# A change to a kernel

A Trainium2 kernel in Tile. Each change is traced through the code before it is run; then its result is given, and at the end why.

## The inputs

From the reference program:

~~~python
D_MODEL = 1024
BATCH = 1
SEQ = 256
DEPTH = 2
MLA_HEADS = 8
MLA_NOPE = 64
MLA_ROPE = 32
MLA_QK = MLA_NOPE + MLA_ROPE
MLA_V = 64
MLA_Q_RANK = 384
MLA_KV_RANK = 256
ROPE_BASE = 10000.0
Q_BLOCK = 128
GLA_HEADS = 4
GLA_DK = 64
GLA_DV = 128
GLA_GATE_RANK = 16
GLA_TAU = 16.0
GLA_CHUNK = 64
S5_CH = 512
S5_GROUP = 16
S5_GROUPS = S5_CH // S5_GROUP
S5_STATE = 64
S5_DT_MIN = 0.001
S5_DT_MAX = 0.1
N_BRANCH = 3
BRANCH_W = 512
D_FF = 4 * D_MODEL
EPS = 1e-6
IN_SIZES = (MLA_Q_RANK, MLA_KV_RANK, MLA_ROPE,
            GLA_HEADS * GLA_DK, GLA_HEADS * GLA_DK, GLA_HEADS * GLA_DV, GLA_GATE_RANK, GLA_HEADS * GLA_DV,
            S5_CH,
            N_BRANCH * D_MODEL)
D_IN = sum(IN_SIZES)
DEPTH_2 = 1
HEAD_DIM = 64
HEADS_PER_GROUP = 8
DILATED_GROUPS = ((128, 1), (512, 4), (2048, 16))
N_GROUPS = len(DILATED_GROUPS)
N_ATTN_HEADS = N_GROUPS * HEADS_PER_GROUP
ATTN_W = N_ATTN_HEADS * HEAD_DIM
ATTN_OUT_W = HEADS_PER_GROUP * HEAD_DIM
BLOCK = 128
RMS_EPS = 1e-6
def setup_inputs(seed=0):
    out = dict(first_inputs(seed))
    for name, value in second_inputs(seed + 1).items():
        if name != "x":
            out[name + "_2"] = value
    return out
def setup_inputs(seed=0):
    import zlib
    import numpy as np
    out = dict(_drawn_inputs(seed))
    spreads = {}
    factors = {'mla_q_norm_g': 8.0,
     'mla_kv_norm_g': 8.0,
     'mla_q_head_g': 8.0,
     'mla_k_head_g': 8.0,
     'gla_b_gate': 2.752,
     'gla_out_g': 5.876,
     's5_lam_re': 64.0,
     's5_b_re': 3.423,
     's5_b_im': 3.375,
     's5_c_re': 3.444,
     's5_c_im': 3.448,
     's5_b_glu': 48.772,
     'gate_b': 8.0,
     'rel_bias_table_2': 8.005,
     'b_glu_2': 18.075,
     'b_dw_2': 9.731,
     'b_conv_ln_2': 18.719,
     'b_conv_out_2': 12.407,
     'g_post_ffn_2': 8.524,
     'g_pre_mix_2': 6.216,
     'g_conv_ln_2': 6.663,
     'g_post_mix_2': 7.252}
    for name, (base, spread) in spreads.items():
        noise = np.random.default_rng([zlib.crc32(name.encode()), seed]).standard_normal(out[name].shape)
        drawn = base * np.exp(spread * noise) if base else spread * noise
        out[name] = __import__('jax').numpy.asarray(drawn.astype(out[name].dtype))
    for name, factor in factors.items():
        out[name] = (out[name] * factor).astype(out[name].dtype)
    return out
~~~

## The kernel

This version passes the check below. Parts that the changes do not touch are left out, as marked.

~~~python
import math
from contextlib import ExitStack
import numpy as np
import concourse.bass as bass
import concourse.tile as tile
from concourse import mybir
from concourse._compat import with_exitstack
F32 = mybir.dt.float32
F32R = mybir.dt.float32r
U32 = mybir.dt.uint32
AF = mybir.ActivationFunctionType
OP = mybir.AluOpType
AX = mybir.AxisListType
P = 128
S = 256
D = 1024
EPS = 1e-6
NEG = -1e30
BIG = 3.0e38
PI = math.pi
# ... lines 21 to 24 left out
TWO_PI_LO = 2.0 * math.pi - 6.28125
GELU_C = math.sqrt(2.0 / math.pi)
# ... lines 27 to 34 left out
def _pp_cols():
    cols, n = {}, 0
    for l in range(2):
        for name, w in _PP1:
            cols[name, l] = (n, n + w)
            n += w
    for name, w in _PP2:
        cols[name] = (n, n + w)
        n += w
    return cols, n
PP_COLS, PP_N = _pp_cols()
_CST = [("ident", 128), ("ones", 128), ("cmask", 256), ("gmask", 128), ("reset", 256), ("iota", 64),
        ("cos", 32), ("sin", 32)]
CST_COLS = {}
# ... lines 49 to 53 left out
def f_blocks(w, l, c0, nk, n=1):
    return [(w, l, k, c0 + P * j, c0 + P * (j + 1)) for j in range(n) for k in range(nk)]
def t_blocks(w, l, ks, c0, c1):
    return [(w, l, k, c0, c1) for k in ks]
# ... lines 58 to 60 left out
        out += [("w_in", l, k, C_GLR, C_GLR + 16), (None, 16), ("w_in", l, k, C_KPE, C_KPE + 32)]
    return out
def blk_w(b):
    return b[1] if b[0] is None else b[4] - b[3]
class Plan:
# ... lines 66 to 71 stand in the diff
        self.items.append((blocks, fn))
    def do(self, fn):
        self.items.append((None, fn))
    def step(self, gen, n=1, pri=0):
# ... lines 76 to 88 left out
    def units(self):
        return [b for b, _ in self.items if b is not None]
# ... lines 91 to 104 left out
def make(k, tc, ins, out, dbg=None):
    nc = tc.nc
    plan = Plan()
    k.nc, k.tc = nc, tc
    plan.tc = tc
    def split(H, L, src, scale=None):
        if scale is None:
            nc.scalar.activation(H, src, AF.Copy)
            nc.vector.tensor_sub(L, src, H)
        else:
            nc.scalar.activation(H, src, AF.Copy, scale=scale)
            nc.vector.scalar_tensor_tensor(L, src, scale, H.bitcast(F32), op0=OP.mult, op1=OP.subtract)
    def mm_f(ps, H, L, aH, aL, nk, off=0, m=P):
        for i in range(nk):
            w = slice((off + i) * m, (off + i + 1) * m)
            nc.tensor.matmul(ps, H[:, w], aH[:, i, :], start=(i == 0), stop=False)
            nc.tensor.matmul(ps, H[:, w], aL[:, i, :], start=False, stop=False)
            nc.tensor.matmul(ps, L[:, w], aH[:, i, :], start=False, stop=(i == nk - 1))
    def mm_t(ps, aH, aL, ki, t, H, L, cols, start, stop):
# ... lines 124 to 130 stand in the diff
        o = sm(n, f"rsq{n}") if out is None else out
        nc.gpsimd.tensor_tensor(o, m, k.mhalf[:, 0:1].to_broadcast([P, n]), op=OP.pow)
        return o
    def mm_tile():
        return k.ps_mm.tile([P, 512], F32, tag="mm", name="mm")
    def acc_tile():
        return k.ps_acc.tile([P, 512], F32, tag="acc", name="acc")
# ... lines 138 to 141 left out
    def t2(name="t2", shape=(P, 512), dt=F32):
        return k.main.tile(list(shape), dt, tag="t2", name=name)
    def t1(name="t1", shape=(P, 256), dt=F32):
        return k.main.tile(list(shape), dt, tag="t1", name=name)
    def behind(first, second):
        tc.add_manual_dep(second.ins, first.ins.name,
                          mybir.DependencyInfo(mybir.DependencyClass.Sync, mybir.DependencyReason.DATA))
    def dump(name, ap):
        if dbg is not None and name in dbg:
            nc.sync.dma_start(dbg[name], ap)
    def dump_x(name):
        if dbg is not None and name in dbg:
            for t in range(2):
                nc.sync.dma_start(dbg[name][:, t, :], k.xt[t])
    k.__dict__.update(split=split, mm_f=mm_f, mm_t=mm_t, sm=sm, rsq=rsq, mm_tile=mm_tile,
                      behind=behind, acc_tile=acc_tile, tr_tile=tr_tile, t4=t4, t2=t2, t1=t1, dump=dump, dump_x=dump_x)
    return plan
def norm_rs(k, ss, eps=EPS * D):
    m = k.sm(1, "nm")
    k.nc.vector.tensor_scalar(m, ss[:, 0:1], ss[:, 1:2], eps, op0=OP.add, op1=OP.add)
    return k.rsq(m, 1)
def transpose_half(k, t, q, src, g, dst):
    nc = k.nc
    ts = slice(t * P, (t + 1) * P)
    ps = {"m": k.mm_tile, "a": k.acc_tile, "t": k.tr_tile}[NT[2 * t + q]]()
    for j in range(4):
        c = q * 4 + j
        nc.tensor.transpose(ps[:, j * P:(j + 1) * P], src[:, c * P:(c + 1) * P], k.ident)
    H, L, i = dst(4 * q)
    if g is None:
        k.split(H[:, i:i + 4, ts], L[:, i:i + 4, ts], ps.rearrange("p (c n) -> p c n", c=4))
    else:
        for j in range(4):
            k.split(H[:, i + j, ts], L[:, i + j, ts], ps[:, j * P:(j + 1) * P], g[:, 4 * q + j:4 * q + j + 1])
def sumsq(k, src_half, ss, h):
    junk = k.nrm.tile([P, 512], F32, tag="junk", name="junk")
    k.nc.scalar.activation(junk, src_half, AF.Square, accum_out=ss[:, h:h + 1])
def raw_pair(k):
# ... lines 180 to 182 left out
def pair_of(h):
    return lambda c: (h[0], h[1], c)
def x_half(t, h, k):
    return k.xt[t][:, h * 512:(h + 1) * 512]
def residual_raw(k, t, accs, scale, g, dst):
    nc = k.nc
    with k.tc.high_priority(PRI_N):
        for h in range(2):
            xs = x_half(t, h, k)
            if scale is None:
# ... lines 193 to 195 left out
            transpose_half(k, t, h, k.xt[t], g, dst)
def token_ss(k, t):
    ss = k.sm(2, f"ss{t}")
    for h in range(2):
        sumsq(k, x_half(t, h, k), ss, h)
    return ss
def norm_full(k, t, rsn, ss, gb, dst):
    nc = k.nc
    rs = norm_rs(k, ss)
    nc.vector.tensor_scalar(rsn[:, t:t + 1], rs, math.sqrt(D), None, op0=OP.mult)
    xn = k.nrm.tile([P, D], F32, tag="xn", name="xn")
    nc.vector.scalar_tensor_tensor(xn, k.xt[t], rsn[:, t:t + 1], gb, op0=OP.mult, op1=OP.mult)
    for q in range(2):
        transpose_half(k, t, q, xn, None, dst)
def row_tile(k, i, name):
    gb = k.t4(name)
    k.nc.sync.dma_start(gb, k.ins["rows"][i:i + 1, :].partition_broadcast(P))
    return gb
def post_residual(k, t, accs, gb, eps=EPS * D):
    nc = k.nc
    ss = k.sm(2, "ssp")
# ... lines 217 to 220 left out
    sumsq(k, accs[0], ss, 0)
    scaled(0)
    sumsq(k, accs[1], ss, 1)
    rs = norm_rs(k, ss, eps)
    scaled(1)
    for h in range(2):
        xs = x_half(t, h, k)
        nc.vector.scalar_tensor_tensor(xs, ag[h], rs, xs, op0=OP.mult, op1=OP.add)
        yield h, slice(h * 512, (h + 1) * 512), xs
def spill_x(k, t):
    k.nc.sync.dma_start(k.xd[t], k.xt[t])
def full_norm(k, st, row, h):
    gb = row_tile(k, row, "gnorm")
    st.rsn = k.small.tile([P, 2], F32, tag="rsn", name="rsn")
    for t in range(2):
        norm_full(k, t, st.rsn, token_ss(k, t), gb, pair_of(h))
    st.hrs = k.small.tile([P, 2], F32, tag="hrs", name="hrs")
    k.nc.vector.tensor_scalar(st.hrs, st.rsn, 0.5, None, op0=OP.mult)
def load_x(k, src):
    k.xt = []
    for t in range(2):
        x = k.t4(f"x{t}")
        k.nc.sync.dma_start(x, src[t])
        k.xt.append(x)
def new_h(k):
    hH = k.act.tile([P, 8, S], F32R, tag="hH", name="hH")
    hL = k.act.tile([P, 8, S], F32R, tag="hL", name="hL")
    return hH, hL
def s5_setup(k, l, st):
    nc = k.nc
    pp = k.pp
    sp = k.s5p
    lre, lim, ldt = pp("lre", l), pp("lim", l), pp("ldt", l)
    def v(name):
        return sp.tile([P, 16], F32, tag=name, name=name)
    def raw(name, i):
        t = k.t2(name, (P, 32, 16))
        nc.sync.dma_start(t.rearrange("p a i -> p (a i)"), k.ins["s5p"][l, :, i * 512:(i + 1) * 512])
        return t
    st.c, st.cs = raw("s5c", 2), raw("s5cs", 3)
    b, bs = raw("s5b", 0), raw("s5bs", 1)
# ... lines 262 to 272 left out
    st.f, st.r, st.ET, st.F = f, r, {}, {}
# ... lines 274 to 308 left out
    st.EL = sp.tile([P, 2, 4, 16, 2], F32, tag="EL", name="EL")
    for c in range(2):
        nc.scalar.activation(st.EL[:, 0, :, :, c], LR, AF.Copy)
        nc.scalar.activation(st.EL[:, 1, :, :, c], LI, AF.Copy, scale=(-1.0, 1.0)[c])
    for x, c in ((st.c, 1), (st.cs, 0)):
        xv = x.rearrange("p (j c) i -> p c j i", c=2)[:, c]
        nc.scalar.activation(xv, xv, AF.Copy, scale=-1.0)
    st.b, st.bs = b, bs
# ... lines 317 to 321 left out
    for c in range(2):
        nc.scalar.activation(bs.rearrange("p (j c) i -> p c j i", c=2)[:, c],
                             b.rearrange("p (j c) i -> p c j i", c=2)[:, 1 - c], AF.Copy)
# ... lines 325 to 336 left out
def s5_expand(k, dst, src):
    for g in range(2):
        rows, cols = slice(64 * g, 64 * g + 64), slice(16 * g, 16 * g + 16)
# ... lines 340 to 355 left out
        ps = pts[hq]
# ... lines 357 to 360 left out
    st.F[ct] = s5_powers(k, st, "s5f", 4, st.c, st.cs, ct, OP.subtract)
# ... lines 362 to 364 left out
    ps = k.tr_tile()
# ... lines 366 to 398 left out
    st.Sn = k.t4("Sn", (P, 16, 64))
    nc.scalar.activation(st.Sn, rm, AF.Sin, scale=-TWO_PI_DN)
    nc.scalar.activation(ph, rm, AF.Sin, scale=PI)
    nc.scalar.activation(ph, ph, AF.Square)
    nc.scalar.activation(ph, ph, AF.Copy, scale=-2.0, bias=1.0)
    st.C = ph
    nc.vector.tensor_tensor(rm, bcm(k.reset[:, 0:64], 16), bcl(r4, 64), op=OP.mult)
    st.D = rm
# ... lines 407 to 410 left out
    ps = k.tr_tile()
# ... lines 412 to 417 left out
    ps = k.acc_tile()
# ... lines 419 to 447 left out
    ps = k.acc_tile()
# ... lines 449 to 470 left out
    st.y = k.t4("s5y", (P, 4, S))
# ... lines 472 to 484 left out
    st.g2 = k.t4("s5g2", (P, 4, S))
    nc.vector.scalar_tensor_tensor(st.g2, w, 1.0, y, op0=OP.add, op1=OP.mult)
    st.gH = k.t4("s5gH", (P, 4, S), F32R)
    st.gL = k.t4("s5gL", (P, 4, S), F32R)
    k.split(st.gH, st.gL, st.g2, 0.5)
    st.oH = k.t4("s5oH", (P, 4, S), F32R)
    st.oL = k.t4("s5oL", (P, 4, S), F32R)
def s5_glu_tile(k, l, st, n, H, L, off):
    nc = k.nc
    ps = k.mm_tile()
# ... lines 495 to 500 left out
def gla(k, l, st):
    nc = k.nc
    pp = k.pp
    bg = pp("bgate", l)
    ps = k.acc_tile()
# ... lines 506 to 534 left out
    ps = k.tr_tile()
    for tt in range(2):
# ... lines 537 to 542 left out
        ps = k.acc_tile()
        psv = ps.rearrange("p (a b c) -> p a b c", a=2, b=2)
        rows = slice(64 * par, 64 * par + 64)
        for tt in range(2):
# ... lines 547 to 549 left out
        for tt in range(2):
# ... lines 551 to 572 left out
    st.goH = k.t4("goH", (P, 4, S), F32R)
    st.goL = k.t4("goL", (P, 4, S), F32R)
# ... lines 575 to 581 left out
        for tt, T, half in todo:
# ... lines 583 to 586 left out
        for tt, T, half in todo:
# ... lines 588 to 592 left out
    for tt in range(2):
        ss = k.sm(4, "gss")
# ... lines 595 to 614 left out
    ps = k.tr_tile()
# ... lines 616 to 623 left out
    st.rs = k.small.tile([P, 4], F32, tag="mla_rs", name="mla_rs")
    k.rsq(m, 4, st.rs)
    st.rs2 = k.small.tile([P, 4], F32, tag="mla_rs2", name="mla_rs2")
# ... lines 627 to 629 left out
    ps = k.tr_tile()
# ... lines 631 to 634 left out
    st.ssk = k.sm(2, "ssk")
# ... lines 636 to 638 left out
    st.kr = k.small.tile([P, 2, 32], F32, tag="kr", name="kr", bufs=1)
# ... lines 640 to 646 left out
def rope_tables(k, l, st):
    nc = k.nc
    st.gA, st.gB = [], []
    cos, sin = k.cos.rearrange("p (t c) -> p t c", t=2), k.sin.rearrange("p (t c) -> p t c", t=2)
    for i, nm in enumerate(("qrow", "krow")):
        g = k.pp(nm, l)
        gA = k.small.tile([P, 2, 32], F32, tag=f"gA{i}", name=f"gA{i}", bufs=1)
        gB = k.small.tile([P, 2, 32], F32, tag=f"gB{i}", name=f"gB{i}", bufs=1)
# ... lines 655 to 661 left out
def mla_q_evac(k, l, st, t, ps):
# ... lines 663 to 666 left out
    ss = k.sm(4, "qss")
    nc.vector.tensor_reduce(ss, sq, axis=AX.X, op=OP.add)
    nc.vector.tensor_scalar(ss, ss, st.rs2[:, t:t + 1], 1.0 / 96, op0=OP.mult, op1=OP.mult)
    nc.vector.tensor_scalar(ss, ss, EPS, None, op0=OP.add)
    rh = k.rsq(ss, 4)
# ... lines 672 to 674 left out
    ra = k.small.tile([P, 4, 32], F32, tag="ropea", name="ropea", bufs=1)
    rb = k.small.tile([P, 4, 32], F32, tag="ropeb", name="ropeb")
    gA, gB = st.gA[0][:, t], st.gB[0][:, t]
    nc.vector.tensor_tensor(ra, qn[:, :, 64:96], bcm(gA, 4), op=OP.mult)
    nc.vector.tensor_tensor(rb[:, :, 0:16], qn[:, :, 80:96], bcm(gB[:, 0:16], 4), op=OP.mult)
    nc.vector.tensor_tensor(rb[:, :, 16:32], qn[:, :, 64:80], bcm(gB[:, 16:32], 4), op=OP.mult)
    nc.vector.tensor_add(qn[:, :, 64:96], ra, rb)
    return qn
def mla_kv_evac(k, l, st, t, ps, v):
# ... lines 684 to 687 left out
    ss = k.sm(4, "kss")
    nc.vector.tensor_reduce(ss, sq, axis=AX.X, op=OP.add)
    nc.vector.tensor_scalar(ss, ss, st.rs2[:, 2 + t:3 + t], st.ssk[:, t:t + 1], op0=OP.mult, op1=OP.add)
    nc.vector.tensor_scalar(ss, ss, 1.0 / 96, EPS, op0=OP.mult, op1=OP.add)
    rh = k.rsq(ss, 4)
# ... lines 693 to 696 left out
    st.made = nc.vector.tensor_tensor(kn[:, :, 64:96], bcm(st.kr[:, t], 4), bcl(rh, 32), op=OP.mult)
    nc.scalar.activation(v, psv[:, :, 64:128], AF.Copy, scale=st.rs[:, 2 + t:3 + t])
    return kn
def mla_attn(k, l, st, hf):
# ... lines 701 to 706 left out
    def turn_qk(pr):
        pts = [k.tr_tile(), k.acc_tile()]
        for ps, src in zip(pts, (st.qn[hf], st.kn[hf])):
            for hh in hs:
                for t in range(2):
                    k.behind(made, nc.tensor.transpose(ps[0:96, (2 * hh + t) * P:(2 * hh + t + 1) * P],
                                                       src[t][:, 2 * pr + hh, :], k.ident))
        qk[pr] = []
        for ps, g in zip(pts, ("qhg", "khg")):
            dst = k.t2("mla_T", (P, 2, S))
            nc.scalar.activation(dst[0:96].rearrange("p a b -> p (a b)"), ps[0:96], AF.Copy,
                                 scale=k.pp(g, l)[0:96, :])
            qk[pr].append(dst)
    def scores(pr):
        qT, kT = qk.pop(pr)
        pss = [k.acc_tile() for _ in hs]
# ... lines 723 to 742 left out
    def turn_p(pr):
        pts = [k.tr_tile(), k.acc_tile()]
# ... lines 745 to 749 left out
        for hh in hs:
            pTs[pr].append(k.t2("mla_pT"))
            last[pr] = nc.scalar.activation(pTs[pr][hh][:, 0:384], pts[hh][:, 0:384], AF.Copy)
    def values(pr):
        pos[pr] = k.acc_tile()
# ... lines 755 to 759 left out
    def evac(pr):
        k.split(st.moH[:, 2 * hf + pr], st.moL[:, 2 * hf + pr], pos[pr][:, 0:S])
# ... lines 762 to 775 left out
    evac(0)
# ... lines 777 to 783 left out
    evac(1)
    yield
class TAcc:
    def __init__(self, k, n, hold=None):
        self.k, self.n, self.hold = k, n, HOLD if hold is None else hold
        self.accs = [[k.acc_tile() for _ in range(2)] for _ in range(2)]
        self.held = []
    def mm(self, u, t, aH, aL, ki, H, L, hs=(0, 1)):
        for h in hs:
            self.k.mm_t(self.accs[t][h], aH, aL, ki, t, H, L, slice(h * 512, (h + 1) * 512),
                        u == 0, u == self.n - 1)
    def unit(self, u, aH, aL, ki, H, L):
        self.mm(u, 0, aH, aL, ki, H, L)
        if u < self.n - self.hold:
            self.mm(u, 1, aH, aL, ki, H, L)
        else:
            self.held.append((u, 1, aH, aL, ki, H, L))
    def finish(self):
        for h in range(2):
# ... lines 803 to 809 stand in the diff
        def run(H, L):
            if u == 0:
                box["ps"] = [k.acc_tile(), k.acc_tile()]
            for j in range(2):
                aH, aL, i = src()(2 * u + j)
                k.mm_t(box["ps"][0], aH, aL, i, 0, H, L, slice(512 * j, 512 * j + 512),
                       u == 0 and j == 0, u == 3 and j == 1)
            held.append((u, H, L))
            if u == 3:
                evac(0, box["ps"][0])
                for uu, HH, LL in held:
                    for j in range(2):
                        aH, aL, i = src()(2 * uu + j)
                        k.mm_t(box["ps"][1], aH, aL, i, 1, HH, LL, slice(512 * j, 512 * j + 512),
                               uu == 0 and j == 0, uu == 3 and j == 1)
                evac(1, box["ps"][1])
        return run
# ... lines 827 to 834 stand in the diff
        H, L = k.t4("fH4", (P, 4, S), F32R), k.t4("fL4", (P, 4, S), F32R)
        for n in range(4):
            hid[n] = (H[:, n:n + 1], L[:, n:n + 1])
        hid["4"] = H, L
    H, L = hid["4"]
    ts = slice(t * P, (t + 1) * P)
    ps = k.tr_tile()
# ... lines 842 to 847 stand in the diff
        k.mm_f(ps[:, :S], H, L, st.hH, st.hL, nk)
        with k.tc.high_priority(PRI_E):
            evac(ps)
    plan.unit(blocks, run)
def plan_layer(k, plan, l, st, st_next, row_next):
    nc = k.nc
    def gv_evac(t, ps):
        if t == 0:
            st.gv = k.t4("gv", (P, 2, 512))
        nc.scalar.activation(st.gv[:, t], ps, AF.Copy, scale=st.rsn[:, t:t + 1])
# ... lines 858 to 864 stand in the diff
        th = k.t2("grth")
        nc.scalar.activation(th, ps, AF.Tanh, scale=st.hrs[:, t:t + 1])
        nc.vector.scalar_tensor_tensor(st.sr[:, t], th, 1.0, ps, op0=OP.add, op1=OP.mult)
    t_cols(k, plan, st, "gr", "w_in", l, C_GR, gr_evac, lambda: st.raw, gains)
    def su_evac(n):
        def run(ps):
            if n == 0:
                st.su = k.t4("su", (P, 4, 4, 64))
            nc.scalar.activation(st.su[:, n], ps[:, :S].rearrange("p (n s) -> p s n", s=4), AF.Copy)
        return run
    def kg_evac(ps):
        st.kg = k.t1("kg")
        nc.scalar.activation(st.kg[0:64], ps[0:64, :S], AF.Copy)
    def gqk_evac(name, n, scale):
        def run(ps):
            if n == 0:
                setattr(st, name, k.t2(name, (P, 2, S)))
            nc.scalar.activation(getattr(st, name)[:, n], ps[:, :S], AF.Copy, scale=scale)
        return run
    def lat_evac(name, gname, n):
        def run(ps):
            H = k.main.tile([P, 1, S], F32R, tag="lat", name=name + "H")
            L = k.main.tile([P, 1, S], F32R, tag="lat", name=name + "L")
            k.split(H[:, 0], L[:, 0], ps[:, :S], k.pp(gname, l)[:, n:n + 1])
# ... lines 889 to 894 left out
    st.gt = {}
    st.cqH, st.cqL, st.cqsq, st.ckvH, st.ckvL, st.ckvsq = {}, {}, {}, {}, {}, {}
    def gate_evac(b, n):
        def evac(ps):
# ... lines 899 to 901 left out
            nc.scalar.activation(st.gt[b, n // 2][:, n % 2], ps[:, :S], AF.Tanh, scale=0.5,
                                 bias=k.pp("gateb", l)[:, i:i + 1])
        return evac
    st.mrg = {}
    st.mH, st.mL = {}, {}
    order = []
    def br(b, n2):
        w, src = (("w_br_mla", "mo"), ("w_br_gla", "go"), ("w_br_s5", "o"))[b]
# ... lines 910 to 912 left out
        def run(H, L):
            aH, aL = getattr(st, src + "H"), getattr(st, src + "L")
            ps = k.mm_tile()
            for j in range(2):
                k.mm_f(ps[:, j * S:(j + 1) * S], H, L, aH, aL, 4, 4 * j)
# ... lines 918 to 925 left out
            if mode == 2:
                mH = k.t2("mH", (P, 2, S), F32R)
                mL = k.t2("mL", (P, 2, S), F32R)
                k.split(mH, mL, m, 0.5)
# ... lines 930 to 937 left out
    def uq(hf):
        def first(H, L):
# ... lines 940 to 943 left out
            st.qps = [k.acc_tile(), k.acc_tile()]
# ... lines 945 to 954 left out
    def ukv(hf):
        def run(H, L):
            st.kn[hf] = []
            for t in range(2):
                ps = k.acc_tile()
# ... lines 960 to 963 left out
    st.qn, st.kn = {}, {}
    fns = {"glu": glu, "uq": uq, "ukv": ukv}
    def cols(name, c0, evac):
        def emit(n):
            f_unit(k, plan, st, f_blocks("w_in", l, c0 + n * P, 8), evac(n))
        fns[name] = emit
    cols("su", C_SU, su_evac)
    cols("gq", C_GQ, lambda n: gqk_evac("gq", n, 0.125))
    cols("gk", C_GK, lambda n: gqk_evac("gk", n, 1.0))
    cols("cq", C_CQ, lambda n: lat_evac("cq", "qg", n))
    cols("ckv", C_CKV, lambda n: lat_evac("ckv", "kvg", n))
    def kg(n):
        def run(H, L):
            ps = k.mm_tile()
            k.mm_f(ps[0:64, :S], H, L, st.hH, st.hL, 8, m=64)
# ... lines 979 to 981 left out
    for b in range(3):
        cols(f"g{b}_", C_GT + b * D, lambda n, b=b: gate_evac(b, n))
# ... lines 984 to 986 left out
    for tok in SCHED[l].split():
# ... lines 988 to 994 left out
    box = {}
    def wout(n):
        def run(H, L):
            if n == 0:
                box["a"] = TAcc(k, 8)
                load_x(k, k.ins["x"].rearrange("(t p) d -> t p d", p=P) if l == 0 else k.xd)
            box["a"].unit(n, st.mH.pop(n), st.mL.pop(n), 0, H, L)
        plan.unit(t_blocks("w_out", l, (n,), 0, D), run)
    for n2 in range(4):
        br((set(range(3)) - set(order[:2])).pop(), n2)
# ... lines 1005 to 1009 left out
    def norm2():
        a = box["a"]
        h = new_h(k)
        g = k.pp("n2g", l)
        residual_raw(k, 0, a.accs[0], None, g, pair_of(h))
        a.finish()
        residual_raw(k, 1, a.accs[1], None, g, pair_of(h))
        st.hH, st.hL = h
        st.r2 = k.small.tile([P, 2], F32, tag="r2", name="r2")
        for t in range(2):
            ss = token_ss(k, t)
# ... lines 1021 to 1036 left out
    def ff1(n):
        def evac(ps):
# ... lines 1039 to 1041 left out
            hH = k.t1("fH", (P, 1, S), F32R)
            hL = k.t1("fL", (P, 1, S), F32R)
# ... lines 1044 to 1046 left out
    def ff2(n):
        def run(H, L):
            if n == 0:
                box["f"] = TAcc(k, 32)
            hH, hL = hid.pop(n)
# ... lines 1052 to 1057 left out
    nxt = 0
# ... lines 1059 to 1073 left out
        nx.raw = raw_pair(k)
# ... lines 1075 to 1080 left out
        nx.hH, nx.hL = h
# ... lines 1082 to 1084 left out
    st.hb = k.small.tile([P, 4], F32, tag="hb", name="hb")
# ... lines 1086 to 1093 left out
    st.cv = k.main.tile([P, 8, S], F32, tag="cv", name="cv")
# ... lines 1095 to 1123 left out
def tok_bcast(k, v):
    nc = k.nc
    ps = k.acc_tile()
    for t in range(2):
        dg = k.small.tile([P, P], F32, tag="diag", name="diag", bufs=1)
        nc.vector.tensor_scalar(dg, k.ident, v[:, t:t + 1], None, op0=OP.mult)
        nc.tensor.matmul(ps[:, t * P:(t + 1) * P], k.ones, dg, start=True, stop=True)
    return ps
# ... lines 1132 to 1137 left out
    ps = k.tr_tile()
# ... lines 1139 to 1144 left out
def conv_ln(k, st):
    nc = k.nc
    cv = [st.cv[:, 4 * i:4 * i + 4] for i in range(2)]
    ps = chan_sum(k, cv, True)
# ... lines 1149 to 1156 left out
    ps = chan_sum(k, sq, False)
# ... lines 1158 to 1161 left out
    rb = tok_bcast(k, rs)[:, :S]
    yield
    st.cH = [k.t4("cH", (P, 4, S), F32R) for _ in range(2)]
    st.cL = [k.t4("cL", (P, 4, S), F32R) for _ in range(2)]
    for h, c in enumerate(cv):
        nc.vector.tensor_tensor(c, c, bcm(rb, 4), op=OP.mult)
# ... lines 1168 to 1181 left out
    ps = k.tr_tile()
# ... lines 1183 to 1188 left out
def attn2(k, st, sp):
# ... lines 1190 to 1203 left out
        ps = [k.acc_tile() for _ in hs]
# ... lines 1205 to 1214 left out
    for i in hs:
# ... lines 1216 to 1222 left out
        for b, cs in enumerate(blocks):
            scaled = nc.scalar.activation(s[i][:, :, cs], s[i][:, :, cs], AF.Copy, scale=sm[:, b:b + 1])
        yield
    pTs, last = {}, {}
    def turn(g):
        pTs[g] = []
        pts = [k.tr_tile(), k.acc_tile()]
# ... lines 1230 to 1233 left out
        for i in hs:
            pTs[g].append(k.t2("pT2"))
            last[g] = nc.scalar.activation(pTs[g][i][:, 0:384].rearrange("p (b c) -> p b c", b=3)[:, :, ::-1],
                                           pts[i][:, 0:384].rearrange("p (b c) -> p b c", b=3), AF.Copy)
# ... lines 1238 to 1247 left out
    po = k.acc_tile()
# ... lines 1249 to 1257 left out
    k.split(st.aoH[:, sp], st.aoL[:, sp], po[:, 0:S])
    yield
def plan_second(k, plan, st):
    nc = k.nc
    Q0, K0, V0, A0, G0, ZA, ZC = 0, 1536, 3072, 4608, 5632, 6656, 7680
    st.v2, st.q, st.k, st.u = {}, {}, {}, {}
    def gains(u):
        return [k.pp("gpre")[:, i:i + 1] for i in (2 * u, 2 * u + 1)]
    def v_cols(g):
        def evac(t, ps):
            if t == 0:
                st.v2[g] = k.t4(f"v2_{g}", (P, 2, 512))
            if g < RAW_V:
                nc.scalar.activation(st.v2[g][:, t], ps, AF.Copy, scale=st.rsn[:, t:t + 1])
            else:
                nc.scalar.activation(st.v2[g][:, t], ps, AF.Copy)
        if g < RAW_V:
            t_cols(k, plan, st, "v", "w_in_2", 0, V0 + 512 * g, evac, lambda: st.raw, gains)
        else:
            t_cols(k, plan, st, "v", "w_in_2", 0, V0 + 512 * g, evac, lambda: pair_of((st.hH, st.hL)))
    def glu_a(i):
        def evac(ps):
            st.ga = k.t1("ga")
            nc.scalar.activation(st.ga, ps[:, :S], AF.Identity, bias=k.pp("bglua")[:, i:i + 1])
        f_unit(k, plan, st, f_blocks("w_in_2", 0, A0 + i * P, 8), evac)
    def glu_gate(i):
        def evac(ps):
            th = k.t1("g2th")
            nc.scalar.activation(th, ps[:, :S], AF.Tanh, scale=0.5, bias=k.pp("bglug")[:, i:i + 1])
# ... lines 1287 to 1290 left out
        f_unit(k, plan, st, f_blocks("w_in_2", 0, G0 + i * P, 8), evac)
    def qk_unit(nm, c0, tl, key, scale):
        def evac(ps):
# ... lines 1294 to 1297 left out
            nc.scalar.activation(o, ps[:, :S].rearrange("p (t c) -> p t c", t=2) if nm == "q" else ps[:, :S],
                                 AF.Copy, scale=scale)
            (st.q if nm == "q" else st.k)[key] = d
        f_unit(k, plan, st, f_blocks("w_in_2", 0, c0 + tl * P, 8), evac)
    def z_unit(d, c0, n):
        def evac(ps):
# ... lines 1304 to 1306 left out
        f_unit(k, plan, st, f_blocks("w_in_2", 0, c0 + n * P, 8), evac)
    za, zc, mm, m1, box = {}, {}, {}, {}, {}
    def merge(n2):
# ... lines 1310 to 1313 left out
        k.split(mH, mL, a, 0.5)
# ... lines 1315 to 1328 left out
    def conv_out(n):
        def run(H, L):
# ... lines 1331 to 1338 left out
            nc.scalar.activation(x, ps[:, :S], AF.Identity, bias=k.pp("bconv")[:, n:n + 1])
# ... lines 1340 to 1346 left out
    def mix(n):
        def run(H, L):
            if n == 0:
                box["a"] = TAcc(k, 8)
                load_x(k, k.xd)
            mH, mL = mm.pop(n)
            box["a"].unit(n, mH, mL, 0, H, L)
        plan.unit(t_blocks("w_mix_out_2", 0, (n,), 0, D), run)
    def heads():
        st.aoH = k.t4("aoH", (P, 4, S), F32R)
        st.aoL = k.t4("aoL", (P, 4, S), F32R)
# ... lines 1358 to 1364 left out
    for tok in SCHED2.split():
# ... lines 1366 to 1369 left out
            plan.drain(*chains[tok[1:]])
        else:
            fns[name](int(n))
    def norm2():
# ... lines 1374 to 1400 stand in the diff
            nc.vector.tensor_mul(s, ps[:, :S], st.rsB)
            nc.scalar.activation(s, s, AF.Silu)
            sg[i] = s
        f_unit(k, plan, st, f_blocks("w_ffn_in_2", 0, i * P, 8), evac)
    def ffu(i):
        def evac(ps):
            s = sg.pop(i)
            nc.vector.tensor_tensor(s, ps[:, :S], s, op=OP.mult)
            hH = k.t1("fH", (P, 1, S), F32R)
            hL = k.t1("fL", (P, 1, S), F32R)
            k.split(hH[:, 0], hL[:, 0], s)
            hid[i] = (hH, hL)
        f_unit(k, plan, st, f_blocks("w_ffn_in_2", 0, FFN_H + i * P, 8), evac)
    def ffo(i):
        def run(H, L):
            if i == 0:
                box["f"] = TAcc(k, 22)
            hH, hL = hid.pop(i)
            box["f"].unit(i, hH, hL, 0, H, L)
        plan.unit(t_blocks("w_ffn_out_2", 0, (i,), 0, D), run)
    def g4_evac(t, ps):
        sg["4", t] = k.t2("ffs4")
        nc.scalar.activation(sg["4", t], ps, AF.Silu, scale=st.rsn[:, t:t + 1])
    def u4_evac(t, ps):
        s = sg.pop(("4", t))
# ... lines 1426 to 1432 stand in the diff
        ffu(i)
        for _ in range(2 if i < 7 else 1):
            ffo(nxt)
            nxt += 1
    ffo(21)
    def fin():
        a = box["f"]
        gb = row_tile(k, 1, "gpost")
        nc.vector.tensor_scalar(gb, gb, math.sqrt(D), None, op0=OP.mult)
        for t in range(2):
            if t:
                a.finish()
            with k.tc.high_priority(PRI_M):
                for _, cs, xs in post_residual(k, t, a.accs[t], gb, st.eps2[:, t:t + 1]):
                    nc.sync.dma_start(k.out[t * P:(t + 1) * P, cs], xs)
    plan.do(fin)
AHEAD = 3
PRI_W = 1
PRI_E = 1
# ... lines 1452 to 1459 stand in the diff
    "g2_3 g2_4 a !s g2_0 g2_1 a a a a a g2_6 a a a glu0 a uq1 glu1 a g2_7 b2_0 g2_5 b2_1 ukv1 b b g0_6 b b b g0_0 "
    "b2_2 b b g0_1 g0_4 g0_2 b2_3 b g0_3 !a b !b g0_7 g0_5",
    "kg gk0 gq0 su0 su1 su3 su2 s s cq0 gq1 s l gk1 s s l s cq1 s cq2 s l l s g2_0 ckv0 l ckv1 l s s s g2_1 t l t "
    "s g2_2 g2_3 l uq0 ukv0 l l a !s glu0 a !l a g2_4 a glu1 a g2_7 a g2_5 g2_6 a b2_0 b2_1 b2_2 uq1 a b2_3 ukv1 "
# ... lines 1464 to 1477 left out
def build_plan(k, tc, ins, out, dbg=None):
    plan = make(k, tc, ins, out, dbg)
    k.ins, k.out = ins, out
    sts = [K(), K(), K()]
    plan.do(lambda: first(k, sts[0]))
    plan_layer(k, plan, 0, sts[0], sts[1], 3)
    plan_layer(k, plan, 1, sts[1], sts[2], 4)
    plan_second(k, plan, sts[2])
    return plan
def first(k, st):
    nc = k.nc
    k.xt = [k.t4(f"x{t}") for t in range(2)]
    nc.sync.dma_start(k.ident, k.ins["cst"][:, 0:P])
    for t in range(2):
        for h in range(2):
            nc.sync.dma_start(x_half(t, h, k), k.ins["x"][t * P:(t + 1) * P, h * 512:(h + 1) * 512])
        if t == 0:
            nc.sync.dma_start(k.ppt[:, 0:8], k.ins["pp"][:, 0:8])
    nc.vector.memset(k.mhalf, -0.5)
    nc.gpsimd.memset(k.am, 0.0)
    nc.gpsimd.memset(k.W, 0.0)
    nc.gpsimd.memset(k.s5ep, 0.0)
    nc.gpsimd.memset(k.s5F, 0.0)
    st.raw = raw_pair(k)
    for t in range(2):
        for q in range(2):
            transpose_half(k, t, q, k.xt[t], None, st.raw)
def second(k, st):
    nc = k.nc
    nc.sync.dma_start(k.ppt[:, 8:], k.ins["pp"][:, 8:])
    nc.sync.dma_start(k.cst[:, P:], k.ins["cst"][:, P:])
    nc.sync.dma_start(k.wg, k.ins["wg"])
    h = new_h(k)
    full_norm(k, st, 2, h)
    st.hH, st.hL = h
    for name, l in (("outg", 0), ("outg", 1), ("gateb", 0), ("gateb", 1), ("bglug", None), ("wdw", None)):
        nc.vector.tensor_scalar(k.pp(name, l), k.pp(name, l), 0.5, None, op0=OP.mult)
_SMALL_INS = ["x", "cst", "pp", "wg", "s5p", "oneh", "rtab", "rows"]
@with_exitstack
def tile_kernel(ctx: ExitStack, tc: tile.TileContext, wst, x, cst, pp, wg, s5p, oneh, rtab, rows, out, dbg=None):
    nc = tc.nc
    k = K()
    ins = dict(x=x, cst=cst, pp=pp, wg=wg, s5p=s5p, oneh=oneh, rtab=rtab, rows=rows)
    plan = build_plan(k, tc, ins, out, dbg)
    pool = lambda name, bufs=1, **kw: ctx.enter_context(tc.tile_pool(name=name, bufs=bufs, **kw))
    PS = bass.MemoryType.PSUM
    const = pool("const")
    k.small = pool("small", 2)
    k.s5p = pool("s5p")
    k.act = pool("act")
    wraw = pool("wraw", 3)
    whl = pool("whl", 4)
# ... lines 1530 to 1532 left out
    k.tr_y = k.acc_tile
    k.dram = pool("dr", 1, space=bass.MemoryType.DRAM)
    k.xd = k.dram.tile([2, P, D], F32, tag="xd", name="xd")
    k.cst = const.tile([P, CST_N], F32, name="cst")
    k.ppt = const.tile([P, PP_N], F32, name="ppt")
# ... lines 1538 to 1541 left out
    def ppf(name, l=None):
        a, b = PP_COLS[name] if l is None else PP_COLS[name, l]
        return k.ppt[:, a:b]
    k.pp = ppf
# ... lines 1546 to 1555 left out
        def tile(self, shape, dt, tag, name):
            return self.pool.tile(shape, dt, tag=tag, name=name, bufs=self.bufs[tag])
# ... lines 1558 to 1563 left out
        def tile(self, shape, dt, tag, name):
            if tag == "xn":
                return k.t4(name)
            return k.t2(name)
    k.nrm = Nrm()
    units = plan.units()
    offs, o = [], 0
    for b in units:
# ... lines 1572 to 1604 stand in the diff
def _rel_bucket(d):
    f = np.float32
    df = np.maximum(d, 1).astype(f)
    large = 16 + (np.log(df / f(16)) / f(math.log(2048 / 16)) * f(16)).astype(np.int32)
    return np.where(d < 16, d, np.minimum(large, 31))
def _constants():
    f = np.float32
    c = np.zeros((P, CST_N), f)
    def put(name, a):
        lo, hi = CST_COLS[name]
        c[:, lo:hi] = a
# ... lines 1616 to 1636 left out
def _pack(inp):
    f = np.float32
    A = {n: np.asarray(v) for n, v in inp.items()}
    def cols(v):
        return v.reshape(-1, P).T
    pp = np.zeros((P, PP_N), f)
    def put(key, a):
        lo, hi = PP_COLS[key]
        pp[:a.shape[0], lo:hi] = a
    for l in range(2):
        for nm, src in (("n1g", "norm1_g"), ("n2g", "norm2_g"), ("gateb", "gate_b"), ("qg", "mla_q_norm_g"),
                        ("kvg", "mla_kv_norm_g"), ("bgate", "gla_b_gate"), ("bglu", "s5_b_glu"),
                        ("outg", "gla_out_g")):
            put((nm, l), cols(A[src][l]))
        put(("d", l), cols(A["s5_d"][l].reshape(-1)))
        for nm, src in (("qhg", "mla_q_head_g"), ("khg", "mla_k_head_g")):
            v = np.ones((96, 1), f)
            v[:64, 0] = A[src][l][:64]
            put((nm, l), v)
        for nm, src in (("qrow", "mla_q_head_g"), ("krow", "mla_k_head_g")):
            put((nm, l), np.broadcast_to(A[src][l][64:96], (P, 32)))
        for nm, src in (("lre", "s5_lam_re"), ("lim", "s5_lam_im")):
            put((nm, l), A[src][l].reshape(16, P).T)
        put(("ldt", l), np.repeat(A["s5_log_dt"][l].reshape(16, 2).T, 64, axis=0))
    for nm, src in (("gpre", "g_pre_mix_2"), ("gffn", "g_pre_ffn_2"), ("bdw", "b_dw_2"), ("gln", "g_conv_ln_2"),
                    ("bln", "b_conv_ln_2"), ("bconv", "b_conv_out_2")):
        put(nm, cols(A[src][0]))
    put("bglua", cols(A["b_glu_2"][0][:D]))
    put("bglug", cols(A["b_glu_2"][0][D:]))
# ... lines 1666 to 1674 left out
    return {
        "x": A["x"].reshape(S, D),
        "cst": cst,
        "pp": pp,
# ... lines 1679 to 1685 left out
def _unit_order():
    return build_plan(K(), None_TC(), {}, None).units()
class None_TC:
    nc = None
def _stream(inp):
    A = {n: np.asarray(v) for n, v in inp.items()}
    parts = []
    for blocks in _unit_order():
        row = []
        for b in blocks:
            if b[0] is None:
                row.append(np.zeros((P, b[1]), np.float32))
            else:
                w, l, r, c0, c1 = b
                row.append(A[w][l][r * P:(r + 1) * P, c0:c1])
# ... lines 1701 to 1703 left out
def kernel(**inputs):
    import concourse.bacc as _bacc
    import concourse.tile as _tile
    from concourse import mybir as _mybir
    from concourse.bass_utils import run_bass_kernel_spmd as _run
    host = {"wst": _stream(inputs), **_pack(inputs)}
    nc = _bacc.Bacc("TRN2", target_bir_lowering=False, num_devices=1)
    arrays, args = {}, []
    for name in ["wst"] + _SMALL_INS:
        a = np.ascontiguousarray(host[name])
# ... lines 1714 to 1720 stand in the diff
~~~

## The check

Each version is built for the chip and then run in the instruction-level simulator with its race detector on. The run must end, and the outputs must be finite and agree with the reference within bounds. A version can fail by a data race, a semaphore race, a deadlock, NaN or inf, wrong values, a read of memory that it has not written, or a refusal by the build. The simulator fills memory that was never written with NaN and refuses most reads of bytes that still belong to an earlier tile. Tile gives a tile its slot at its first write; tiles of one tag take their slots in the order in which the code first writes them, while other ready work may be reordered; a deadlock over slots is found when the kernel is built.

## Change 1, to the kernel above

~~~diff
--- before.py
+++ after.py
@@ -66,6 +66,7 @@
     def __init__(self):
         self.items = []
         self.scales = {}
+        self.late = set()
     def unit(self, blocks, fn, scale=None):
         if scale is not None:
             self.scales[len(self.units())] = scale
@@ -124,7 +125,7 @@
         tt = slice(t * P, (t + 1) * P)
         nc.tensor.matmul(ps, aH[:, ki, tt], H[:, cols], start=start, stop=False)
         nc.tensor.matmul(ps, aH[:, ki, tt], L[:, cols], start=False, stop=False)
-        nc.tensor.matmul(ps, aL[:, ki, tt], H[:, cols], start=False, stop=stop)
+        k.last_mm = nc.tensor.matmul(ps, aL[:, ki, tt], H[:, cols], start=False, stop=stop)
     def sm(n, name="sm"):
         return k.small.tile([P, n], F32, tag=name, name=name)
     def rsq(m, n, out=None):
@@ -803,7 +804,7 @@
             for a in self.held:
                 self.mm(*a, hs=(h,))
         self.held = []
-def t_cols(k, plan, st, name, w, l, c0, evac, src, gains=None, after=None):
+def t_cols(k, plan, st, name, w, l, c0, evac, src, gains=None, after={}):
     held = []
     box = {}
     def fn(u):
@@ -827,8 +828,8 @@
     for u in range(4):
         plan.unit(t_blocks(w, l, (2 * u, 2 * u + 1), c0, c0 + 512), fn(u),
                   None if gains is None else lambda u=u: gains(u))
-        if u == 0 and after is not None:
-            plan.do(after)
+        if u in after:
+            plan.do(after[u])
 def hid4(k, hid, t, r):
     nc = k.nc
     if t == 0:
@@ -842,6 +843,9 @@
     for n in range(4):
         nc.tensor.transpose(ps[:, n * P:(n + 1) * P], r[:, n * P:(n + 1) * P], k.ident)
     k.split(H[:, :, ts], L[:, :, ts], ps.rearrange("p (c n) -> p c n", c=4))
+def behind_last(k, fn):
+    with k.tc.issue_after(k.last_mm.ins):
+        fn()
 def f_unit(k, plan, st, blocks, evac, nk=8):
     def run(H, L):
         ps = k.mm_tile()
@@ -858,7 +862,7 @@
     def gains(u):
         return [k.pp("n1g", l)[:, i:i + 1] for i in (2 * u, 2 * u + 1)]
     t_cols(k, plan, st, "gv", "w_in", l, C_GV, gv_evac, lambda: st.raw, gains,
-           (lambda: second(k, st)) if l == 0 else None)
+           {0: lambda: second(k, st)} if l == 0 else {})
     def gr_evac(t, ps):
         if t == 0:
             st.sr = k.t4("sr", (P, 2, 512))
@@ -1374,27 +1378,33 @@
         a = box["a"]
         gb = row_tile(k, 0, "gpost")
         nc.vector.tensor_scalar(gb, gb, math.sqrt(D), None, op0=OP.mult)
-        h = new_h(k)
-        for t in range(2):
-            if t:
-                a.finish()
+        st.hH, st.hL = h = new_h(k)
+        st.rsn = k.small.tile([P, 2], F32, tag="rsn", name="rsn")
+        st.eps2 = k.small.tile([P, 2], F32, tag="eps2", name="eps2")
+        def tile_chain(t):
             with k.tc.high_priority(PRI_M):
                 for q, _, _ in post_residual(k, t, a.accs[t], gb):
                     transpose_half(k, t, q, k.xt[t], k.pp("gffn"), pair_of(h))
-        st.hH, st.hL = h
-        st.rsn = rsn = k.small.tile([P, 2], F32, tag="rsn", name="rsn")
-        st.eps2 = k.small.tile([P, 2], F32, tag="eps2", name="eps2")
-        for t in range(2):
+        def tile_stats(t):
             ss = token_ss(k, t)
-            nc.vector.tensor_scalar(rsn[:, t:t + 1], norm_rs(k, ss), math.sqrt(D), None, op0=OP.mult)
+            nc.vector.tensor_scalar(st.rsn[:, t:t + 1], norm_rs(k, ss), math.sqrt(D), None, op0=OP.mult)
             nc.vector.tensor_scalar(ss[:, 0:1], ss[:, 0:1], ss[:, 1:2], EPS * D, op0=OP.add, op1=OP.add)
             nc.vector.tensor_scalar(st.eps2[:, t:t + 1], ss[:, 0:1], EPS, None, op0=OP.mult)
-        rb = tok_bcast(k, rsn)
+        box["chain"], box["stats"] = tile_chain, tile_stats
+        tile_chain(0)
+        a.finish()
+    def norm2_second():
+        box["chain"](1)
+        box["stats"](0)
+    def norm2_rows():
+        rb = tok_bcast(k, st.rsn)
         st.rsB = k.t1("rsB")
         nc.scalar.activation(st.rsB, rb[:, :S], AF.Copy)
         k.dump_x("xm")
     plan.do(norm2)
     hid, sg = {}, {}
+    n0 = len(plan.units())
+    plan.late |= {n0 + 1, n0 + 2, n0 + 3}
     def ffg(i):
         def evac(ps):
             s = k.t1("ffs")
@@ -1426,7 +1436,9 @@
         nc.vector.tensor_tensor(s, ps, s, op=OP.mult)
         hid4(k, hid, t, s)
     for c0, evac in ((0, g4_evac), (FFN_H, u4_evac)):
-        t_cols(k, plan, st, "ff", "w_ffn_in_2", 0, c0, evac, lambda: pair_of((st.hH, st.hL)))
+        t_cols(k, plan, st, "ff", "w_ffn_in_2", 0, c0, evac, lambda: pair_of((st.hH, st.hL)),
+               after={} if c0 else {AT: lambda: behind_last(k, norm2_second), 2: lambda: box["stats"](1)})
+    plan.do(norm2_rows)
     nxt = 0
     for i in range(4, 22):
         ffg(i)
@@ -1452,8 +1464,10 @@
 CV = (0, 0, 1, 1)
 CONV_A = (3, 7, 11, 15, 19, 23, 27)
 NT = "mtmt"
+AT1 = 1
 PRI_N = 30
 PRI_M = 30
+AT = 1
 SCHED = (
     "su0 kg s s s su2 s su1 su3 gk0 s gq0 s gq1 s s cq0 gk1 l s cq2 s l s ckv0 l g1_1 ckv1 l s l s l l s cq1 s l "
     "s g1_2 g1_0 t s g1_4 t s l l l g1_6 g1_3 s s g1_7 !l g1_5 b1_0 s s b1_1 s b1_2 s s uq0 s b1_3 g2_2 ukv0 s "
@@ -1572,33 +1586,42 @@
         offs.append(o)
         o += P * sum(blk_w(x) for x in b)
     ready = {}
-    def fetch(i):
-        with tc.high_priority(PRI_W):
-            fetch_(i)
-    def fetch_(i):
-        n = sum(blk_w(x) for x in units[i])
-        raw = wraw.tile([P, 1024], F32, tag="raw", name="raw")
-        nc.sync.dma_start(raw[:, :n], bass.AP(tensor=wst.tensor, offset=wst.offset + offs[i], ap=[[n, P], [1, n]]))
-        H = whl.tile([P, 1024], F32R, tag="wH", name="wH")
-        L = whl.tile([P, 1024], F32R, tag="wL", name="wL")
-        if i in plan.scales:
-            lo = 0
-            for b, sc in zip(units[i], plan.scales[i]()):
-                hi = lo + blk_w(b)
-                k.split(H[:, lo:hi], L[:, lo:hi], raw[:, lo:hi], sc)
-                lo = hi
-        else:
-            k.split(H[:, :n], L[:, :n], raw[:, :n])
-        ready[i] = (H, L)
+    raws = {}
+    def load(n):
+        for i in range(len(raws), min(n, len(units))):
+            with tc.high_priority(PRI_W):
+                w = sum(blk_w(x) for x in units[i])
+                raws[i] = wraw.tile([P, 1024], F32, tag="raw", name="raw")
+                nc.sync.dma_start(raws[i][:, :w],
+                                  bass.AP(tensor=wst.tensor, offset=wst.offset + offs[i], ap=[[w, P], [1, w]]))
+    def divide(n):
+        for i in range(k.divided, min(n, len(units))):
+            with tc.high_priority(PRI_W):
+                w = sum(blk_w(x) for x in units[i])
+                H = whl.tile([P, 1024], F32R, tag="wH", name="wH")
+                L = whl.tile([P, 1024], F32R, tag="wL", name="wL")
+                if i in plan.scales:
+                    lo = 0
+                    for b, sc in zip(units[i], plan.scales[i]()):
+                        hi = lo + blk_w(b)
+                        k.split(H[:, lo:hi], L[:, lo:hi], raws[i][:, lo:hi], sc)
+                        lo = hi
+                else:
+                    k.split(H[:, :w], L[:, :w], raws[i][:, :w])
+                ready[i] = (H, L)
+            k.divided = i + 1
+    k.load, k.divide, k.divided = load, divide, 0
     done = 0
-    nxt = 0
     for blocks, fn in plan.items:
         if blocks is None:
             fn()
             continue
-        while nxt <= min(done + AHEAD, len(units) - 1):
-            fetch(nxt)
-            nxt += 1
+        for i in range(done + AHEAD + 1):
+            load(i + 1)
+            if i not in plan.late or i <= done:
+                divide(i + 1)
+            else:
+                break
         H, L = ready.pop(done)
         done += 1
         fn(H, L)
@@ -1714,7 +1737,7 @@
         arrays[f"in_{name}_dram"] = a
         args.append(nc.dram_tensor(f"in_{name}_dram", a.shape, _mybir.dt.from_np(a.dtype), kind="ExternalInput").ap())
     o = nc.dram_tensor("out_0_dram", (S, D), _mybir.dt.from_np(np.dtype("float32")), kind="ExternalOutput").ap()
-    with _tile.TileContext(nc, schedule_with_timeline_sim=True) as tc:
+    with _tile.TileContext(nc) as tc:
         tile_kernel(tc, *args, o)
     r = _run(nc, [arrays], core_ids=[0])
     return np.asarray(r.results[0]["out_0_dram"]).reshape(1, S, D)
~~~

### Trace

1. The hunks in the diff's order.
   - `Plan`: adds the set `late`.
   - `mm_t`: keeps its third matmul as `k.last_mm`.
   - `t_cols`: `after` becomes a dict from unit number to callback.
   - `behind_last`: new, wraps a callback in `tc.issue_after`.
   - `plan_layer`: passes `{0: second}` or `{}`.
   - `plan_second.norm2`: split into `norm2` (chain of token tile 0, then `a.finish()`), `norm2_second`, a `stats(1)` callback and `norm2_rows`. Touches hH/hL, tags rsn, eps2, t2, acc, mm and tr.
   - `plan.late |= {n0+1, n0+2, n0+3}`.
   - `AT1`, `AT`: constants.
   - `fetch` becomes `load` (tag raw, 3 slots) and `divide` (tags wH and wL, 4 slots each).
   - `kernel`: drops `schedule_with_timeline_sim=True`.

2. `t_cols`. `if u in after: plan.do(after[u])` follows the `plan.unit` of that u. With `{0: second}` the layer-0 order is unchanged. In the second part, the gate call has keys 1 and 2, so the plan order is: norm2, u0, u1, norm2_second, u2, stats(1), u3, four FFN_H units, norm2_rows. The default `{}` is never mutated. The lambdas capture `box`, which is `plan_second`'s dict; `t_cols` has its own separate `box`. `AT` is a module global resolved when the plan is built, after the module is loaded.

3. Does anything read tile 1 of hH/hL before it is written? Units u0 to u3 call `k.mm_t(box["ps"][0], aH, aL, i, 0, ...)`, so columns 0:128 only, which `tile_chain(0)` writes inside norm2. Tile 1 is read only at `if u == 3`, in the loop over `held`. Its writer, `box["chain"](1)`, stands before u2. The chained assignment `st.hH, st.hL = h = new_h(k)` unpacks the pair and also keeps it as `h`, so the transposes and the matmuls address the same two tiles.

4. Statistics. `g4_evac` scales by `st.rsn[:, t:t + 1]` and runs only in u3. Column 0 is written by `stats(0)` in norm2_second, column 1 by `stats(1)` after u2; both stand ahead of u3. `stats(1)` squares `xt[1]` after chain 1 has updated it. `tok_bcast` reads both columns in norm2_rows, and `st.rsB` is first read by `ffg(4)`, planned later. `eps2` is read in `fin`. Every new name therefore has its writer first.

5. PSUM. Can the accumulators block each other? TAcc has four acc tiles, and the pool size is in left-out lines. Taking four slots as the hard case: `accs[1]` stays live until `post_residual(1)` in norm2_second. u0 writes only `ps[0]`, which can take a slot of `accs[0]`, last read by `post_residual(0)`. `ps[1]` is first written in u3, when chain 0 alone has freed a second slot. Chain 1 takes its transpose banks through `NT = "mtmt"`, tags mm and tr, so no acc slot is requested there. `tok_bcast` takes its acc tile after both column groups; its code position and its first-write order agree. No cycle of waits arises.

6. `issue_after(k.last_mm.ins)`. At the time norm2_second is traced, the last `mm_t` call is in u1, j = 1. So the eight transposes of chain 1 get an edge to that matmul on the same engine. Could u1's matmul need something that chain 1 produces? Its operands are hH/hL tile 0 (chain 0), weights n0+1 and `ps[0]`. The weight slot must come from an earlier unit. Mix units held for tile 1 release theirs after `a.finish()`, which is traced in norm2 and depends on `accs[1]` and mH/mL, with no dependence on chain 1. The edge points backward in code and closes no loop. `.ins` on an instruction result is already the form used in `behind`. The true data dependence of the transposes on `xt[1]` is still tracked by Tile; the NoSync edge only adds order.

7. Weight loop by hand.
   - done = 0: i = 0..3, each loaded then divided, as before.
   - A middle done = d away from `late`: `load(i+1)` and `divide(i+1)` advance only at i = d+3; smaller i are no-ops because the ranges start at `len(raws)` and `k.divided`.
   - done = n0-2: i reaches n0+1, which is loaded, is late and above done, so `break`.
   - done = n0: units through n0 are already divided; n0+1 breaks.
   - done = n0+1: i = n0+1 passes `i <= done` and is divided; n0+2 is loaded, then `break`. done = n0+2 is alike.
   - done = n0+3: n0+3 is divided, then n0+4, n0+5 and n0+6 each loaded and divided.
   - The end: both ranges use `min(n, len(units))`.

   `ready.pop(done)` always finds its pair. `n0 = len(plan.units())` counts the same items that index `units`, so n0 is u0 of the gate group.

8. Slots of raw and wH. At most one undivided raw tile is outstanding at a late break, against three slots. At done = n0+3 the divisions of n0+4 to n0+6 are traced before u3, while u0 to u2 weights are still in `held`. Those writes wait for releases by u3's matmuls. The removed loop traced them at the same place, with `fetch(done + 3)` before `fn`. The matmuls of u3 need only units n0 to n0+3, which fit the four slots, so they can proceed without the later divisions.

9. SBUF lifetimes. `gb` (t4) and the residual scratch now live past u1, but no t4 tile is first written before `hid4` in the FFN_H group, which follows norm2_second. The t2 order (chain 0, chain 1, stats, then `ffs4`) is what it was. The tags nm and rsq1 have two slots, and each use ends within its own chain. The t1 tile `rsB` is still the first of its group.

10. Bare plan. `_unit_order` runs `build_plan` with `None_TC`; the new statements there only build closures and fill a set, and `k.last_mm` is not touched. The host stream therefore keeps the same unit order. Dropping `schedule_with_timeline_sim` alters how instructions are ordered, while the tracked dependences remain those of the traced code.

11. Weighing. No suspicion led to a fault. The riskiest new access is u3's read of hH tile 1 after the late chain; it is closed by the plan order of `box["chain"](1)` before u2. What remains open is a slot deadlock under the changed schedule, for which the printed lines show no cycle. A pass is expected.

Verdict before the run: it passes the check (chance of passing: 86 in 100).

### Result

The version passed the check. It also gave the right result on a Trainium2 chip.

## Why change 1 passed

A near version read memory that it had not written, or went out of bounds:

~~~text
RuntimeError: Attempt to read data for sbuf tensor rH_120 (id: 20) accessed memory that's uninitialized
~~~

From that version to this one:

~~~diff
--- before.py
+++ after.py
@@ -111,7 +111,6 @@
     def split(H, L, src, scale=None):
         if scale is None:
-            i = nc.scalar.activation(H, src, AF.Copy)
+            nc.scalar.activation(H, src, AF.Copy)
             nc.vector.tensor_sub(L, src, H)
-            return i
         else:
             nc.scalar.activation(H, src, AF.Copy, scale=scale)
@@ -172,5 +171,5 @@
     H, L, i = dst(4 * q)
     if g is None:
-        return k.split(H[:, i:i + 4, ts], L[:, i:i + 4, ts], ps.rearrange("p (c n) -> p c n", c=4))
+        k.split(H[:, i:i + 4, ts], L[:, i:i + 4, ts], ps.rearrange("p (c n) -> p c n", c=4))
     else:
         for j in range(4):
@@ -864,5 +863,5 @@
         return [k.pp("n1g", l)[:, i:i + 1] for i in (2 * u, 2 * u + 1)]
     t_cols(k, plan, st, "gv", "w_in", l, C_GV, gv_evac, lambda: st.raw, gains,
-           {AT1: lambda: behind_last(k, lambda: first_t(k, st, 1)), 2: lambda: second(k, st)} if l == 0 else {})
+           {0: lambda: second(k, st)} if l == 0 else {})
     def gr_evac(t, ps):
         if t == 0:
@@ -1466,5 +1465,5 @@
 CONV_A = (3, 7, 11, 15, 19, 23, 27)
 NT = "mtmt"
-AT1 = 2
+AT1 = 1
 PRI_N = 30
 PRI_M = 30
@@ -1502,14 +1501,11 @@
 def first(k, st):
     nc = k.nc
-    warm = k.t2("warm")
-    nc.vector.memset(warm, 0.0)
     k.xt = [k.t4(f"x{t}") for t in range(2)]
     nc.sync.dma_start(k.ident, k.ins["cst"][:, 0:P])
-    nc.sync.dma_start(x_half(0, 0, k), k.ins["x"][0:P, 0:512])
-    nc.scalar.dma_start(k.ppt[:, 0:8], k.ins["pp"][:, 0:8])
-    nc.scalar.dma_start(x_half(0, 1, k), k.ins["x"][0:P, 512:1024])
-    k.load(3)
-    for h in range(2):
-        nc.sync.dma_start(x_half(1, h, k), k.ins["x"][P:S, h * 512:(h + 1) * 512])
+    for t in range(2):
+        for h in range(2):
+            nc.sync.dma_start(x_half(t, h, k), k.ins["x"][t * P:(t + 1) * P, h * 512:(h + 1) * 512])
+        if t == 0:
+            nc.sync.dma_start(k.ppt[:, 0:8], k.ins["pp"][:, 0:8])
     nc.vector.memset(k.mhalf, -0.5)
     nc.gpsimd.memset(k.am, 0.0)
@@ -1518,12 +1514,7 @@
     nc.gpsimd.memset(k.s5F, 0.0)
     st.raw = raw_pair(k)
-    for n in (384, 384, 256):
-        ps = k.acc_tile()
-        nc.tensor.matmul(ps[:, 0:n], warm[:, 0:P], warm[:, 0:n], start=True, stop=True)
-    firsts = first_t(k, st, 0)
-    with k.tc.issue_after(firsts[0].ins):
-        k.divide(3)
-def first_t(k, st, t):
-    return [transpose_half(k, t, q, k.xt[t], None, st.raw) for q in range(2)]
+    for t in range(2):
+        for q in range(2):
+            transpose_half(k, t, q, k.xt[t], None, st.raw)
 def second(k, st):
     nc = k.nc
~~~

`after` is now a dict, and a callback that it loses leaves columns unwritten. In the gate call its keys are `AT` and `2`. With `AT = 1` they differ, so `box["chain"](1)` runs after u1 and `box["stats"](1)` after u2, both before u3 reads tile 1 of `st.hH` and column 1 of `st.rsn`. In layer 0 the dict has one key, `{0: lambda: second(k, st)}`, and `first` itself loops `for t in range(2)`, so both halves of `st.raw` are written before any unit.

The near version wrote `{AT1: lambda: behind_last(k, lambda: first_t(k, st, 1)), 2: lambda: second(k, st)}` with `AT1 = 2`. Two equal keys in a Python dict literal leave the last value, so `first_t(k, st, 1)` was dropped without an error. `first` called only `first_t(k, st, 0)`, so columns 128 to 255 of the raw pair had no writer. The u3 loop over `held` calls `k.mm_t` with t = 1 and reads them: likely the read of `rH_120`, since the message names the tensor and not the reader. The deciding rule comes from the code, being Python's treatment of equal keys; the message shows the consequence.

The trace in hindsight. The forecast was right. Steps 2 and 3 decided it: "the gate call has keys 1 and 2" and chain 1 stands before u2, so tile 1 of hH/hL keeps its writer; the near version lost the like writer, that of tile 1 of the raw pair, in the layer-0 dict. Step 2 did not ask what equal keys would do. The recounts hold: i = 0..3 at done = 0, a break at n0+1 when done = n0-2, eight transposes in chain 1, columns 0:128 for tile 0. One sentence of step 8 is false: the removed loop did not trace those divisions "at the same place", since it fetched n0+4 at done = n0+1, n0+5 at done = n0+2 and only n0+6 at done = n0+3. All three still stood before u3, and u3 needs only units n0 to n0+3, so that step's conclusion holds.

Step 5 rests on the left-out acc pool size and on the left-out `scaled` lines. Step 9 rests partly on left-out t4, t2 and t1 slot counts. The result settles step 11's doubt: no slot deadlock arose in this build without `schedule_with_timeline_sim=True`, and the chip result was right.

To carry over. When callbacks move into a dict whose keys mix a tunable constant with literals, evaluate every key: equal keys silently drop a callback. Then check that each slice read later still has its writer.
